# A change to a kernel

A Trainium2 kernel in raw Bass. Each change is traced through the code before it is run; then its result is given, and at the end why.

## The inputs

From the reference program:

~~~python
D_MODEL = 1024
BATCH = 1
SEQ = 256
DEPTH = 2
N_A = DEPTH // 2
N_B = DEPTH - N_A
D_FF = 2816
LRU_WIDTH = D_MODEL
LRU_BLOCKS = 4
LRU_BW = LRU_WIDTH // LRU_BLOCKS
CONV_W = 4
LRU_C = 8.0
N_HEADS = 16
HEAD_DIM = 64
D_ATTN = N_HEADS * HEAD_DIM
Q_BLOCK = 128
EPS = 1e-6
GRID_W = 64
CTX_LEN = 256
FOUR_GROUPS = 4
FOUR_GC = D_MODEL // 8
FOUR_WIDTH = FOUR_GROUPS * FOUR_GC
NA_HEADS = 8
NA_HEAD_DIM = D_MODEL // 16
NA_WIDTH = NA_HEADS * NA_HEAD_DIM
NA_WIN_ROWS = 8
NA_WIN_COLS = 16
POOL_SIZES = (2, 4, 8, 16)
POOL_GC = D_MODEL // len(POOL_SIZES)
MLP_HIDDEN = 4 * D_MODEL
N_MOD = 6
RMS_EPS = 1e-6
N_EVEN = (DEPTH + 1) // 2
N_ODD = DEPTH // 2
_drawn_inputs = setup_inputs
def setup_inputs(seed=0):
    out = dict(first_inputs(seed))
    for name, value in second_inputs(seed + 1).items():
        if name != "x":
            out[name + "_2"] = value
    return out
def setup_inputs(seed=0):
    import zlib
    import numpy as np
    out = dict(_drawn_inputs(seed))
    spreads = {}
    factors = {'ffn1_norm': 8.0,
     'mix_norm': 4.568,
     'a_b_r': 8.0,
     'a_b_i': 8.0,
     'kv_norm': 5.112,
     'k_norm': 8.0,
     'q_norm': 8.0,
     'ffn2_norm': 8.0,
     'norm1_g_2': 7.466,
     'norm2_g_2': 14.7,
     'q_norm_g_2': 24.853,
     'k_norm_g_2': 8.0,
     'rpb_2': 64.0,
     'pool_scale_2': 28.168}
    for name, (base, spread) in spreads.items():
        noise = np.random.default_rng([zlib.crc32(name.encode()), seed]).standard_normal(out[name].shape)
        drawn = base * np.exp(spread * noise) if base else spread * noise
        out[name] = __import__('jax').numpy.asarray(drawn.astype(out[name].dtype))
    for name, factor in factors.items():
        out[name] = (out[name] * factor).astype(out[name].dtype)
    return out
~~~

## The kernel

This version passes the check below. Parts that the changes do not touch are left out, as marked.

~~~python
from contextlib import ExitStack
import numpy as np
from concourse import bass, mybir
F32 = mybir.dt.float32
F32R = mybir.dt.float32r
ALU = mybir.AluOpType
ACT = mybir.ActivationFunctionType
AX_X = mybir.AxisListType.X
P = 128
D = 1024
T = 256
NC = D // P
# ... lines 13 to 27 left out
PHASES = [("ffn0", FFU), ("rec", 8), ("gate", 6), ("r", 2), ("i", 2), ("gate_end", 2), ("wout", 8), ("ffn1", FFU),
          ("k", 8), ("v", 8), ("ffn2", FFU), ("q", 8), ("wo", 8), ("ffn3", FFU),
          ("k2", 4), ("fq2", 8), ("v2", 4), ("four", 2), ("woe", 8), ("mlp0", 4 * MLS),
# ... lines 31 to 40 left out
    FF_ORDER += [("up", _j)] * 2 + [("mod", _j)] * MODS_AT[_j] + [("down", _j - 1)] * (_j > 0)
FF_ORDER += [("down", FFS - 1)]
assert len(FF_ORDER) == FFU and sum(MODS_AT) == 4 * MODG
def ff_at(kind, j):
    return FF_ORDER.index((kind, j))
MOD_COLS = [[4, 5, 0, 1, 6, 7], [8, 9, 2, 3, 10, 11], [0, 1, 2, 3, 4, 5], [6, 7, 8, 9, 10, 11]]
CTX_GROUPS = [2, 3]
MOD_UNIT = {}
for _f in range(4):
    _m = [n for n, (kind, _) in enumerate(FF_ORDER) if kind == "mod"]
    for _i, _p in enumerate(_m):
        MOD_UNIT[AT[f"ffn{_f}"] + _p] = (MODG * _f + _i // 4, _i % 4)
MOD_BACK = {}
for _c, (_g, _q) in MOD_UNIT.items():
    if _q:
        MOD_BACK[_c] = _c - max(c for c in MOD_UNIT if c < _c)
SPLIT = []
for _c in range(UNITS):
    SPLIT.append((SPLIT[-1] if SPLIT else 0) + (_c not in MOD_UNIT))
SMALL = ["ffn1_0", "ffn1_1", "mix_0", "mix_1", "kv", "ffn2_0", "ffn2_1", "n1_0", "n1_1", "n2_0", "n2_1",
         "cw0", "cw1", "cw2", "cw3", "cb", "br", "bi", "lam", "pscale"]
COL = {n: NC * i for i, n in enumerate(SMALL)}
COL["cond"] = NC * len(SMALL)
COL["bmod"] = COL["cond"] + 2 * NC
COL["kg"] = COL["bmod"] + 2 * NMOD * NC
COL["qg"], COL["qg2"], COL["kg2"] = COL["kg"] + 1, COL["kg"] + 2, COL["kg"] + 3
NSMALL = COL["kg"] + 4
CC = {"ident": 0, "ones": 128, "tri": 256, "headsum": 384, "stick": 512, "colmask": 896, "headbc": 960}
NCONST = CC["headbc"] + NC * P
NLATE = 1024 + 2 * P
STICK = T + P
TABW = 4 * 6 * HD
TY = {n: NC * i for i, n in enumerate(["cond", "cond2", "negabs", "e", "den", "q", "q2", "poly", "sp8", "nsp8", "relu",
                                       "G1", "Gc", "G2", "H1", "H2", "Gp", "s", "na", "na_rest"])}
OPS = {n: i for i, n in enumerate("ffn0 mix0 y ffn1 kv ffn2 mix1 att ffn3 even mixed mlp0 mlp1".split())}
ACC = {n: i for i, n in enumerate("ffn0 rec r i gate wout ffn1 k v ffn2 q wo ffn3 k2 fq2 v2 woe mlp0 pool mlp1".split())}
RD = {n: i for i, n in enumerate("ffn0 rec gate wout ffn1 k v ffn2 wo ffn3 k2 fq2 v2 woe mlp0 pool mlp1".split())}
NORMS = "start ffn0 wout ffn1 ctx ffn2 wo ffn3 woe mlp0 pool".split()
# ... lines 79 to 85 stand in the diff
HNP = {"k": 0, "qa": 4, "qb": 6, "q2": 8, "k2": 10}
HEAD_BANK = {"k": 0, "qa": 4, "qb": 4, "q2": 4, "k2": 5}
CTX_FROM = 10
ATT_PUMP = [AT["wo"] + 4, AT["wo"] + 6] + [AT["ffn3"] + _g for _g in range(6)]
STEPS = {"ffn0": 0, "ffn1": FFS, "ffn2": 2 * FFS, "ffn3": 3 * FFS, "mlp0": 4 * FFS, "mlp1": 4 * FFS + MLS}
class Signals:
    def __init__(self, sem):
        self.params_in = sem("params_in")
        self.consts_in = sem("consts_in")
        self.mixer_consts_in = sem("mixer_consts_in")
        self.x_in = sem("x_in")
        self.ctx_in = sem("ctx_in")
        self.late_in = sem("late_in")
        self.poolmat_in = sem("poolmat_in")
        self.out_done = sem("out_done")
        self.hi_ready = sem("hi_ready")
        self.lo_ready = sem("lo_ready")
        self.unit_used = sem("unit_used")
        self.operand_hi = sem("operand_hi")
        self.operand_ready = sem("operand_ready")
        self.acc_ready = sem("acc_ready")
# ... lines 107 to 112 stand in the diff
        self.root_ready = sem("root_ready")
        self.up_ready = sem("up_ready")
        self.up_scaled = sem("up_scaled")
        self.gated = sem("gated")
        self.relu_done = sem("relu_done")
        self.shift_hi = sem("shift_hi")
        self.shift_lo = sem("shift_lo")
        self.hid_f32 = sem("hid_f32")
        self.hid_hi_ready = sem("hid_hi_ready")
        self.hid_ready = sem("hid_ready")
        self.cond_silu = sem("cond_silu")
        self.mod_mac = sem("mod_mac")
        self.mod_summed = sem("mod_summed")
        self.mod_read = sem("mod_read")
        self.ctx_summed = sem("ctx_summed")
        self.ctx_read = sem("ctx_read")
        self.dve_chain = sem("dve_chain")
        self.lam_abs = sem("lam_abs")
        self.lam_exp = sem("lam_exp")
        self.lam_ready = sem("lam_ready")
        self.conv_first = sem("conv_first")
        self.conv_tap = sem("conv_tap")
        self.xc_hi = sem("xc_hi")
        self.xc_lo = sem("xc_lo")
        self.gelu_done = sem("gelu_done")
        self.gates_read = sem("gates_read")
        self.mixed_in = sem("mixed_in")
        self.lru_tanh = sem("lru_tanh")
        self.lru_decay = sem("lru_decay")
        self.lru_m2 = sem("lru_m2")
        self.lru_sqrt = sem("lru_sqrt")
        self.lru_y = sem("lru_y")
        self.head_sq = sem("head_sq")
        self.head_sum = sem("head_sum")
        self.head_ms = sem("head_ms")
        self.head_root = sem("head_root")
        self.head_rs = sem("head_rs")
# ... lines 150 to 193 left out
def build(nc, stream, x_in, ctx_in, small, consts, late, poolmat, tab, out):
    with ExitStack() as es:
# ... lines 196 to 211 left out
        buf = [sb(f"buf{n}", 2048) for n in range(5)]
# ... lines 213 to 249 left out
        def half(b):
            return slice(b * 512, (b + 1) * 512)
        def bank2(b):
            return psum[:, b, :].rearrange("p (k t) -> p k t", k=2)
        def over2(row):
            return row.unsqueeze(1).broadcast_to([P, 2, T])
        def sem(name):
            return es.enter_context(nc.semaphore(name))
        S = Signals(sem)
        raw_landed = [sem(f"raw_landed{n}") for n in range(RING // 2)]
        tab_in = [sem(f"tab_in{n}") for n in range(2)]
        block = es.enter_context(nc.Block())
        @block.sync
        def _(sp):
            sp.dma_start(prm[:, :], small).then_inc(S.params_in, 16)
            def load(pair, src, i=0):
                slot = pair % (RING // 2)
                sp.dma_start(raw[:, 2 * slot * UNIT:2 * (slot + 1) * UNIT], src).then_inc(raw_landed[slot], 16)
            for pair in range(RING // 2):
                load(pair, stream[pair])
                if pair == 0:
                    sp.dma_start(x_t[:, :], x_in).then_inc(S.x_in, 16)
                if pair == 1:
                    sp.dma_start(cst[:, 0:CC["tri"]], consts[:, 0:CC["tri"]]).then_inc(S.consts_in, 16)
            with sp.Fori(1, UNITS // RING) as i:
                for slot in range(RING // 2):
                    sp.wait_ge(S.lo_ready, RING * i + 2 * slot + 2 - RING)
                    load(slot, stream[i * (RING // 2) + slot])
            sp.wait_ge(S.out_done, 4 * 16)
        @block.gpsimd
        def _(pool):
            gp = nc.gpsimd
            def sum_squares(n):
                m = POOL_SUMS[NORMS[n]]
                for b in range(1, 4):
                    pool.wait_ge(S.sq_ready, 4 * n + b + 1)
                    if b > 1:
                        pool.wait_ge(S.pool_sum, 3 * m + b - 1)
# ... lines 288 to 294 stand in the diff
                if name == "ctx":
                    pool.dma_start(buf[3][:, :], ctx_in).then_inc(S.ctx_in, 16)
                if name == "woe":
                    pool.wait_ge(S.acc_ready, 4 * ACC["ffn3"] + 4)
                    pool.dma_start(buf5[:, 0:NLATE], late).then_inc(S.late_in, 16)
                    pool.wait_ge(S.v2_turned, 4)
                    pool.dma_start(buf[2][:, 0:TABW], tab[0]).then_inc(tab_in[0], 16)
                    pool.wait_ge(S.mixed_lo, 4)
                    pool.dma_start(buf[4][:, 0:TABW], tab[1]).then_inc(tab_in[1], 16)
# ... lines 304 to 310 stand in the diff
            sc = nc.scalar
            nxt = [0]
            def split_hi(c):
                if c in MOD_UNIT:
                    return
                slot = c % RING
                act.wait_ge(raw_landed[slot // 2], 16 * (c // RING + 1))
                before = [n for n in range(c - RING, -1, -RING) if n not in MOD_UNIT]
                if before:
                    act.wait_ge(S.unit_used, SPLIT[before[0]] + 1)
                u = slice(slot * UNIT, (slot + 1) * UNIT)
                sc.activation(w_hi[:, u], raw[:, u], ACT.Copy).then_inc(S.hi_ready, 1)
            def pump_to(last):
                while nxt[0] <= min(last, UNITS - 1):
                    split_hi(nxt[0])
                    nxt[0] += 1
            def x_updated(name, b):
                if name == "start":
                    act.wait_ge(S.x_in, 16)
                    act.wait_ge(S.params_in, 16)
                else:
                    act.wait_ge(S.acc_read, 4 * RD[name] + b + 1)
            def square(n, src, b):
                if b == 0 and n:
                    act.wait_ge(S.ms_psum, n)
                sc.activation(buf[4][:, half(b)], src[:, half(b)], ACT.Square).then_inc(S.sq_ready, 1)
            def root(name):
                act.wait_ge(S.ms_ready, NRM[name] + 1)
                sc.activation(root_t[:, 0:T], ms[:, 0:T], ACT.Sqrt).then_inc(S.root_ready, 1)
            def gain_operand(gain, name, norm=True, early=0):
                for b in range(4):
                    x_updated(name, b)
                    for k in (2 * b, 2 * b + 1):
                        sc.activation(u_hi[:, k, 0:T], x[:, k, :], ACT.Identity, scale=col(gain, k))\
                          .then_inc(S.operand_hi, 1)
                    if norm:
                        square(NRM[name], x_t, b)
                pump_to(early - 1)
                if norm and name in ROOTS:
                    root(name)
            def norm_only(name, early=0):
                for b in range(4):
                    x_updated(name, b)
                    square(NRM[name], x_t, b)
# ... lines 355 to 384 left out
            def mlp_operand(name, gain, b):
# ... lines 386 to 388 left out
                square(NRM[name], x_t, b)
# ... lines 390 to 404 left out
            def head_norm(name, t, pieces, w):
                for b in range(pieces):
                    act.wait_ge(S.acc_read, 4 * RD["fq2" if name == "q2" else name] + b + 1 + (2 if name == "q2" else 0))
                    sc.activation(buf[4][:, half(b)], t[:, half(b)], ACT.Square).then_inc(S.head_sq, 1)
# ... lines 409 to 441 left out
            pump_to(AT["wout"] - 1)
            r, ig, tn = ck(buf[2]), ck(buf[3]), ck(buf[4])
            def gate_sigmoid(dst, bias, name):
                for k in range(NC):
                    act.wait_ge(S.acc_ready, 4 * ACC[name] + k // 2 + 1)
# ... lines 447 to 450 left out
            act.wait_ge(S.ms_psum, NRM["ffn0"] + 1)
# ... lines 452 to 454 left out
            pump_to(AT["wout"] + 1)
# ... lines 456 to 459 left out
            def mult_root(b):
                act.wait_ge(S.lru_m2, b + 1)
                sc.activation(buf[4][:, half(b)], buf[4][:, half(b)], ACT.Sqrt).then_inc(S.lru_sqrt, 1)
            def gelu(b):
                act.wait_ge(S.acc_read, 4 * RD["gate"] + b + 1)
                sc.activation(buf[1][:, half(b)], buf[1][:, half(b)], ACT.Gelu_apprx_tanh).then_inc(S.gelu_done, 1)
# ... lines 466 to 476 left out
            pump_to(AT["wout"] + 3)
# ... lines 478 to 480 left out
            pump_to(AT["wout"] + 5)
# ... lines 482 to 484 left out
            gain_operand("ffn2_0", "wout", early=AT["ffn1"] + 4)
# ... lines 486 to 488 left out
            act.wait_ge(S.ms_psum, NRM["ffn1"] + 1)
# ... lines 490 to 492 left out
            act.wait_ge(S.acc_ready, 4 * ACC["v"] + 4)
# ... lines 494 to 496 left out
            for b in range(4):
                square(NRM["ctx"], buf[3], b)
            pump_to(AT["ffn2"] + 3)
            act.wait_ge(S.ms_ready, NRM["ctx"] + 1)
# ... lines 501 to 504 left out
            act.wait_ge(S.ms_psum, NRM["ffn2"] + 1)
            def q_square(b):
                act.wait_ge(S.acc_ready, 4 * ACC["q"] + b + 1)
# ... lines 508 to 548 left out
            act.wait_ge(S.ms_psum, NRM["ffn3"] + 1)
# ... lines 550 to 555 left out
            for qt in range(2):
# ... lines 557 to 559 left out
                sc.activation(buf[4][:, half(qt)], psum[:, 6 + qt, :], ACT.Copy).then_inc(S.f_out, 1)
            for kt in range(4):
                act.wait_ge(S.v2_turned, kt + 1)
                sc.activation(buf[3][:, half(kt)], psum[:, kt, :], ACT.Copy).then_inc(S.v2_out, 1)
# ... lines 564 to 596 left out
            for n in range(16):
# ... lines 598 to 600 left out
                if n < 5:
                    pump_to(AT["woe"] + n)
# ... lines 603 to 607 left out
            for b in range(4):
                mlp_operand("woe", "G2", b)
            pump_to(AT["mlp0"] + AHEAD + 1)
            root("woe")
# ... lines 612 to 615 left out
            for step in range(7):
# ... lines 617 to 620 left out
                if 1 <= step < 5:
                    g = step - 1
                    act.wait_ge(S.pool_turned, g + 1)
                    sc.activation(buf[1][:, half(g)], psum[:, 4 + g, :], ACT.Copy).then_inc(S.pool_tok, 1)
# ... lines 625 to 634 left out
            for b in range(4):
                act.wait_ge(S.acc_read, 4 * RD["mlp1"] + b + 1)
                act.dma_start(out[:, half(b)], x_t[:, half(b)]).then_inc(S.out_done, 16)
        @block.vector
        def _(dve):
# ... lines 640 to 642 left out
            def link(ins):
                chain[0] += 1
                ins.then_inc(S.dve_chain, 1)
                dve.wait_ge(S.dve_chain, chain[0])
# ... lines 647 to 654 left out
            def accumulate(acc, w, k, which):
# ... lines 656 to 658 left out
                return ve.scalar_tensor_tensor(acc, w, c, acc, ALU.mult, ALU.add)
# ... lines 660 to 662 left out
            def modulate(c, g, q):
# ... lines 664 to 671 left out
                ctx = f < 2 and idx in CTX_GROUPS
                if ctx and q == 0 and f == 1:
                    dve.wait_ge(S.ctx_summed, 1)
                n = CTX_GROUPS.index(idx) if ctx else None
# ... lines 676 to 680 left out
                if ctx:
                    mac_done(accumulate(ctx_acc[n], w[0], 2 * q, 1))
                dve.wait_ge(S.mod_mac, first)
                ins = accumulate(mod_acc[idx == 1], w[1], 2 * q + 1, 0)
                if ctx:
                    mac_done(ins)
                    dve.wait_ge(S.mod_mac, first + 1)
                    ins = accumulate(ctx_acc[n], w[1], 2 * q + 1, 1)
                ins.then_inc(S.lo_ready, 1)
            def pump_to(last):
                while nxt[0] <= min(last, UNITS - 1):
                    split_lo(nxt[0])
                    nxt[0] += 1
            def acc_ready(name, b):
                dve.wait_ge(S.acc_ready, 4 * ACC[name] + b + 1)
            def inverse_root(m, r, y):
                link(ve.reciprocal(y, r))
                link(ve.scalar_tensor_tensor(r, y, -0.5, m, ALU.mult, ALU.mult))
                link(ve.tensor_tensor(r, r, y, ALU.mult))
                return ve.scalar_tensor_tensor(y, r, 1.5, y, ALU.add, ALU.mult)
            def rms(name):
                n = NRM[name]
                dve.wait_ge(S.ms_psum, n + 1)
                ve.tensor_scalar(ms[:, 0:T], psum[:, NORM_BANK.get(name, 7), 0:T], 1.0 / D, EPS, ALU.mult, ALU.add)\
                  .then_inc(S.ms_ready, 1)
                dve.wait_ge(S.root_ready, ROOTS[name] + 1)
                link(inverse_root(ms[:, 0:T], root_t[:, 0:T], rstd[:, :]))
            def update_x(name, coef=None, banks=range(4)):
                for b in banks:
                    acc_ready(name, b)
                    if coef is None or isinstance(coef, float):
                        ins = ve.scalar_tensor_tensor(x_t[:, half(b)], psum[:, b, :], coef or 1.0, x_t[:, half(b)],
                                                      ALU.mult, ALU.add)
                    else:
                        for k in (2 * b, 2 * b + 1):
                            ins = ve.scalar_tensor_tensor(x[:, k, :], bank2(b)[:, k % 2, :], coef(k), x[:, k, :],
                                                          ALU.mult, ALU.add)
                    ins.then_inc(S.acc_read, 1)
            def gain_operand_lo(op, gain, first=0, end=NC):
                for k in range(first, end):
# ... lines 721 to 726 stand in the diff
                        acc_ready(name, b)
                        ve.scalar_tensor_tensor(x_t[:, half(b)], psum[:, b, :], coef, x_t[:, half(b)],
                                                ALU.mult, ALU.add).then_inc(S.acc_read, 1)
                    if b:
                        for k in (2 * b - 2, 2 * b - 1):
# ... lines 732 to 737 stand in the diff
                                 u_hif[:, :, T:TS], ALU.subtract).then_inc(S.shift_lo, 1)
            def mlp_operand(op, gain, b):
                for k in (2 * b, 2 * b + 1):
                    dve.wait_ge(S.operand_hi, NC * OPS[op] + k + 1)
                    ve.scalar_tensor_tensor(u_lo[:, k, 0:T], x[:, k, :], ty(gain, k), u_hif[:, k, 0:T],
                                            ALU.mult, ALU.subtract).then_inc(S.operand_ready, 1)
            def normed_operand(op, gain, shift):
                v = ck(buf[3])
                for b in range(5):
                    if b < 4:
                        for k in (2 * b, 2 * b + 1):
                            ve.scalar_tensor_tensor(v[:, k, :], x[:, k, :], gain(k), rstd[:, :], ALU.mult, ALU.mult)\
                              .then_inc(S.full_ready, 1)
                    if b:
                        for k in (2 * b - 2, 2 * b - 1):
                            dve.wait_ge(S.operand_hi, NC * OPS[op] + k + 1)
                            ve.scalar_tensor_tensor(u_lo[:, k, 0:T], v[:, k, :], shift(k), u_hif[:, k, 0:T],
                                                    ALU.add, ALU.subtract).then_inc(S.operand_ready, 1)
            def swiglu(name):
                c0, h0 = AT[name], STEPS[name]
                def hidden(j):
                    par = j % 2
                    dve.wait_ge(S.up_ready, h0 + j + 1)
                    ve.tensor_tensor(t2.rearrange("p (k t) -> p k t", k=2), bank2(4 + par), over2(rstd[:, :]),
                                     ALU.mult).then_inc(S.up_scaled, 1)
                    dve.wait_ge(S.gated, h0 + j + 1)
                    ve.tensor_tensor(h32[:, 0:T], sil, t2[:, T:2 * T], ALU.mult).then_inc(S.hid_f32, 1)
                    dve.wait_ge(S.hid_hi_ready, h0 + j + 1)
                    ve.tensor_tensor(hid_lo[:, par, 0:T], h32[:, 0:T], hid_hif[:, par, 0:T], ALU.subtract)\
                      .then_inc(S.hid_ready, 1)
                pump_to(c0 + ff_at("down", 0) - 1)
                for j in range(FFS - 2):
                    hidden(j)
                    pump_to(c0 + ff_at("down", j + 1) - 1)
                    if j in MOD_READ:
                        read_modulation(MODG * int(name[3]) + MOD_READ.index(j))
                    if name == "ffn2" and CTX_FROM <= j <= CTX_FROM + NC:
                        context_operand(j - CTX_FROM)
# ... lines 776 to 779 left out
            def context_operand(k):
# ... lines 781 to 784 left out
                if k:
                    dve.wait_ge(S.ctx_hi, k)
                    ve.scalar_tensor_tensor(u_lo[:, k - 1, T:2 * T], cx[:, k - 1, :], part(0, 0, k - 1, 1),
                                            u_hif[:, k - 1, T:2 * T], ALU.add, ALU.subtract).then_inc(S.ctx_lo, 1)
            MOD_READ = [4, 6, 8, 12, 16]
            def read_modulation(g):
                l, at = g // (2 * MODG), 4 * MOD_COLS[g // MODG][g % MODG]
                dve.wait_ge(S.mod_summed, g + 1)
                ve.tensor_tensor(mod[:, l, at:at + 4, 0], psum[:, 6, 0:8].rearrange("p (m t) -> p m t", t=2)[:, :, 0],
                                 prm[:, COL["bmod"] + 48 * l + at:COL["bmod"] + 48 * l + at + 4], ALU.add)\
                  .then_inc(S.mod_read, 1)
            def read_context_modulation(f):
                dve.wait_ge(S.ctx_summed, f + 1)
                for n, idx in enumerate(CTX_GROUPS):
                    at = 4 * MOD_COLS[f][idx]
                    ins = ve.tensor_tensor(mod[:, 0, at:at + 4, 1],
                                           psum[:, 6, 8 + 8 * n:16 + 8 * n].rearrange("p (m t) -> p m t", t=2)[:, :, 0],
                                           prm[:, COL["bmod"] + at:COL["bmod"] + at + 4], ALU.add)
# ... lines 803 to 806 left out
                    dve.wait_ge(S.ctx_read, 2)
            def scale_gain(dst, l, n, gain, c=0):
                link(ve.scalar_tensor_tensor(ty(dst, n=NC), part(l, n, c=c), 1.0, col(gain, n=NC), ALU.add, ALU.mult))
            def sqrelu(name):
                c0, h0 = AT[name], STEPS[name]
                assert nxt[0] == c0 + AHEAD + 2
                last = min(c0 + 4 * MLS - 2 + AHEAD, UNITS)
                def hidden(j):
                    par = j % 2
                    dve.wait_ge(S.up_ready, h0 + j + 1)
                    ve.tensor_copy(ty("s", n=2).unsqueeze(2), psum[:, 4 + 2 * par:6 + 2 * par, T:T + 1])
                    ve.tensor_tensor(t2.rearrange("p (k t) -> p k t", k=2), psum[:, 4 + 2 * par:6 + 2 * par, 0:T],
                                     over2(rstd[:, :]), ALU.mult).then_inc(S.up_scaled, 1)
                    dve.wait_ge(S.relu_done, h0 - STEPS["mlp0"] + j + 1)
                    ve.tensor_tensor(h32, t2, t2, ALU.mult).then_inc(S.hid_f32, 1)
                    dve.wait_ge(S.hid_hi_ready, h0 + j + 1)
                    ve.tensor_tensor(hid_lo[:, par, :], h32, hid_hif[:, par, :], ALU.subtract).then_inc(S.hid_ready, 1)
                for j in range(MLS):
                    hidden(j)
                    pump_to(min(c0 + 4 * j + 5 + AHEAD, last - 1))
            def head_norm(name, t, chunks, w, gain, b0, between=lambda: None):
                n = HN[name]
                dve.wait_ge(S.head_sum, n + 1)
                ve.tensor_scalar(ms[0:16, 0:w], psum[0:16, HEAD_BANK[name], 0:w], 1.0 / HD, EPS, ALU.mult, ALU.add)\
                  .then_inc(S.head_ms, 1)
                dve.wait_ge(S.head_root, n + 1)
                inverse_root(ms[0:16, 0:w], root_t[0:16, 0:w], head_rs[0:16, 0:w]).then_inc(S.head_rs, 1)
                between()
                for b in range(chunks * w // 512):
                    dve.wait_ge(S.head_bc, HNP[name] + b + 1)
                    ve.scalar_tensor_tensor(t[:, half(b)], t[:, half(b)], col(gain), psum[:, b0 + b, :],
                                            ALU.mult, ALU.mult).then_inc(S.normed, 1)
            dve.wait_ge(S.params_in, 16)
            link(ve.tensor_scalar(ty("relu", n=NC), col("lam", n=NC), -1.0, 0.0, ALU.mult, ALU.max))
            link(ve.tensor_scalar(ty("q", n=NC), col("lam", n=NC), 0.0, None, ALU.max))
            link(ve.tensor_tensor(ty("negabs", n=NC), ty("relu", n=NC), ty("q", n=NC), ALU.add))
            ve.tensor_scalar(ty("negabs", n=NC), ty("negabs", n=NC), -1.0, None, ALU.mult).then_inc(S.lam_abs, 1)
            pump_to(1)
# ... lines 845 to 850 stand in the diff
            update_and_operand("ffn0", "mix0", "mix_0", 0.5)
            read_context_modulation(0)
            link(ve.memset(pad[:, :, 0:CONV - 1], 0.0))
            pump_to(AT["rec"] + AHEAD - 1)
            rms("ffn0")
            pump_to(AT["rec"] + 7 + 3)
            dve.wait_ge(S.lam_exp, 1)
            e, den, q, q2, poly = (ty(n, n=NC) for n in ("e", "den", "q", "q2", "poly"))
            link(ve.tensor_scalar(den, e, 2.0, None, ALU.add))
            link(ve.reciprocal(den, den))
            link(ve.tensor_tensor(q, e, den, ALU.mult))
            link(ve.tensor_tensor(q2, q, q, ALU.mult))
            link(ve.tensor_scalar(poly, q2, 1.0 / 15, None, ALU.mult))
            for m in (13, 11, 9, 7, 5, 3):
                link(ve.scalar_tensor_tensor(poly, poly, 1.0 / m, q2, ALU.add, ALU.mult))
            link(ve.scalar_tensor_tensor(poly, poly, 1.0, q, ALU.add, ALU.mult))
            link(ve.scalar_tensor_tensor(poly, poly, 2.0, ty("relu", n=NC), ALU.mult, ALU.add))
            ve.tensor_scalar(ty("sp8", n=NC), poly, 8.0, None, ALU.mult).then_inc(S.lam_ready, 1)
            ve.tensor_scalar(ty("nsp8", n=NC), poly, -8.0, None, ALU.mult).then_inc(S.lam_ready, 1)
            for b in range(4):
                acc_ready("rec", b)
                ve.tensor_tensor(pad[:, 2 * b:2 * b + 2, CONV - 1:], bank2(b), over2(rstd[:, :]), ALU.mult)\
                  .then_inc(S.acc_read, 1)
            pump_to(AT["gate"] + 3)
            xc = ck(buf[0])
            def xc_lo(b):
                dve.wait_ge(S.xc_hi, b + 1)
                ve.tensor_tensor(u_lo[:, 2 * b:2 * b + 2, T:2 * T], xc[:, 2 * b:2 * b + 2, :],
                                 u_hif[:, 2 * b:2 * b + 2, T:2 * T], ALU.subtract).then_inc(S.xc_lo, 1)
            for b in range(4):
                base = 2 * (CONV - 1) * b
                for tap in range(1, CONV):
                    for kk in range(2):
                        if tap == 1:
                            dve.wait_ge(S.conv_first, 2 * b + kk + 1)
                        else:
                            dve.wait_ge(S.conv_tap, base + 2 * (tap - 2) + kk + 1)
                        k = 2 * b + kk
                        ve.scalar_tensor_tensor(xc[:, k, :], pad[:, k, tap:tap + T], col(f"cw{tap}", k), xc[:, k, :],
                                                ALU.mult, ALU.add).then_inc(S.conv_tap, 1)
# ... lines 891 to 894 left out
            pump_to(AT["wout"] + 1)
            for b in range(4):
                dve.wait_ge(S.gates_read, NC + 2 * b + 2)
                ve.tensor_tensor(buf[3][:, half(b)], buf[3][:, half(b)], buf[0][:, half(b)], ALU.mult)\
                  .then_inc(S.mixed_in, 1)
            def mult_square(b):
                dve.wait_ge(S.lru_decay, 2 * b + 2)
                dve.wait_ge(S.mixed_in, b + 1)
                link(ve.tensor_tensor(buf[0][:, half(b)], buf[2][:, half(b)], buf[2][:, half(b)], ALU.mult))
                ve.scalar_tensor_tensor(buf[4][:, half(b)], buf[0][:, half(b)], 1.0, buf[4][:, half(b)],
                                        ALU.add, ALU.mult).then_inc(S.lru_m2, 1)
            def read_gate(b):
                acc_ready("gate", b)
# ... lines 908 to 910 left out
            def recur(b):
                dve.wait_ge(S.lru_sqrt, b + 1)
                link(ve.tensor_tensor(buf[3][:, half(b)], buf[3][:, half(b)], buf[4][:, half(b)], ALU.mult))
                for k in (2 * b, 2 * b + 1):
                    ins = ve.tensor_tensor_scan(hs[:, k, :], a[:, k, :], ck(buf[3])[:, k, :], 0.0, ALU.mult, ALU.add)
                link(ins)
            def y_full(b):
                dve.wait_ge(S.gelu_done, b + 1)
                ve.tensor_tensor(buf[1][:, half(b)], buf[0][:, half(b)], buf[1][:, half(b)], ALU.mult)\
# ... lines 920 to 937 left out
            pump_to(AT["wout"] + 3)
            recur(2)
            y_full(2)
            pump_to(AT["wout"] + 5)
# ... lines 942 to 946 left out
            update_and_operand("wout", "ffn1", "ffn2_0", 1.0)
            pump_to(AT["ffn1"] + 3)
            rms("wout")
# ... lines 950 to 958 left out
            for b in range(4):
                acc_ready("k", b)
# ... lines 961 to 964 left out
            for b in range(4):
                acc_ready("v", b)
# ... lines 967 to 969 left out
            for b in range(4):
                dve.wait_ge(S.v_turned, b + 1)
                ve.tensor_copy(buf[2][:, half(b)], psum[:, b, :]).then_inc(S.v_out, 1)
            pump_to(AT["ffn2"] + 3)
            dve.wait_ge(S.ms_psum, NRM["ctx"] + 1)
            ve.tensor_scalar(ms[:, T:2 * T], psum[:, 7, 0:T], 1.0 / D, EPS, ALU.mult, ALU.add).then_inc(S.ms_ready, 1)
            dve.wait_ge(S.root_ready, ROOTS["ctx"] + 1)
            rc = head_rs[:, T:2 * T]
            link(inverse_root(ms[:, T:2 * T], root_t[:, T:2 * T], rc))
# ... lines 979 to 981 left out
            dve.wait_ge(S.ms_psum, NRM["ffn2"] + 1)
            ve.tensor_scalar(eps_ms, psum[:, 7, 0:T], EPS / D, EPS * EPS, ALU.mult, ALU.add).then_inc(S.ms_ready, 1)
            pump_to(AT["q"] + 7)
            def q_mean(name):
                dve.wait_ge(S.head_sum, HN[name] + 1)
                dve.wait_ge(S.ms_ready, NRM["ffn2"] + 1)
                ve.scalar_tensor_tensor(q_ms[0:16, :], psum[0:16, HEAD_BANK[name], 0:T], 1.0 / HD, eps_ms[0:16, :],
                                        ALU.mult, ALU.add).then_inc(S.head_ms, 1)
# ... lines 990 to 992 left out
            def q_normed(name, b, spread):
                dve.wait_ge(S.head_bc, HNP[name] + b % 2 + 1)
                ve.scalar_tensor_tensor(buf[0][:, half(b)], buf[0][:, half(b)], col("qg"), psum[:, spread, :],
                                        ALU.mult, ALU.mult).then_inc(S.normed, 1)
            def q_read(b):
                dve.wait_ge(S.head_sq, HNP["qa"] + b + 1)
                link(ve.tensor_copy(buf[0][:, half(b)], psum[:, b, :]))
# ... lines 1000 to 1010 left out
            def mask_scores(g):
# ... lines 1012 to 1016 left out
                ve.scalar_tensor_tensor(by_head(z_slots[g % 4]), psum[:, 6:8, 0:STICK], HD ** -0.5,
                                        stick.unsqueeze(1).broadcast_to([P, 2, STICK]), ALU.mult, ALU.add)\
                  .then_inc(S.z_masked, 1)
            def softplus(g):
                dve.wait_ge(S.l_ready, g + 1)
                d = sp_slots[g % 3]
                ve.scalar_tensor_tensor(d, z_slots[g % 4], 0.0, d, ALU.max, ALU.add).then_inc(S.sp_ready, 1)
# ... lines 1024 to 1061 left out
            link(ve.tensor_tensor(ty("Gp", n=NC), part(1, 2), col("pscale", n=NC), ALU.mult))
            pump_to(AT["fq2"] + 1 + 2)
            for b in range(4):
                acc_ready("k2", b)
                ve.tensor_copy(buf[1][:, half(b)], psum[:, 4 + b, :]).then_inc(S.acc_read, 1)
            pump_to(AT["v2"] + 2)
            for b in range(4):
                acc_ready("fq2", b)
                ve.tensor_copy(buf[0][:, half(b)], psum[:, b, :]).then_inc(S.acc_read, 1)
# ... lines 1071 to 1073 left out
            for b in range(4):
                acc_ready("v2", b)
                ve.tensor_copy(buf[2][:, half(b)], psum[:, b, :]).then_inc(S.acc_read, 1)
            head_norm("k2", buf[1], 4, 512, "kg2", 0, between=lambda: pump_to(AT["four"] + 1))
            tabs = [buf[2], buf[4]]
            def mask_table(n):
                dve.wait_ge(tab_in[n], 16)
                w = tabs[n][:, 0:TABW].rearrange("p (e c) -> p e c", c=HD)
                ve.tensor_tensor(w, w, colmask.unsqueeze(1).broadcast_to([P, TABW // HD, HD]), ALU.add)\
# ... lines 1083 to 1092 left out
            def na_scores(n):
# ... lines 1094 to 1098 left out
                if h % 4 == 0:
                    dve.wait_ge(S.tab_ready, h // 4 + 1)
                at = (h % 4) * 6 * HD + (2 - 2 * qt) * HD
                ve.scalar_tensor_tensor(s[:, 0:T], psum[:, z, 0:T], HD ** -0.5, tabs[h // 4][:, at:at + T],
                                        ALU.mult, ALU.add)
                ve.tensor_scalar(s[:, T:2 * T], psum[:, z, T:2 * T], HD ** -0.5, None, ALU.mult)\
                  .then_inc(S.na_s, 1)
                dve.wait_ge(S.na_s, n + 1)
                a = 4 * (n % 4)
                link(ve.tensor_reduce(ty("na", a), s, AX_X, ALU.max))
                ve.tensor_scalar(ty("na", a + 1), ty("na", a), -1.0, None, ALU.mult).then_inc(S.na_max, 1)
            def na_normalise(n):
                s, a = na_slots[n % 4], 4 * (n % 4)
                dve.wait_ge(S.na_e, n + 1)
                link(ve.reciprocal(ty("na", a + 3), ty("na", a + 2)))
                ve.tensor_scalar(s, s, ty("na", a + 3), None, ALU.mult).then_inc(S.na_p, 1)
            def na_lo(m):
                dve.wait_ge(S.operand_hi, NC * OPS["mixed"] + 4 + m + 1)
                ve.tensor_tensor(u_lo[:, 4 + m, 0:T], psum[:, 4 + m % 2, 0:T], u_hif[:, 4 + m, 0:T],
                                 ALU.subtract).then_inc(S.operand_ready, 1)
            na_scores(0)
            na_scores(1)
            for n in range(16):
                if n < 14:
                    na_scores(n + 2)
                na_normalise(n)
                if 1 <= n < 6:
                    pump_to(AT["woe"] + n - 1)
                if n == 3:
                    mask_table(1)
                if n % 4 == 1 and n > 4:
                    na_lo(n // 4 - 1)
            na_lo(3)
            pump_to(AT["mlp0"] + AHEAD - 1)
            shift_operand(0)
            for b in range(5):
                if b < 4:
# ... lines 1136 to 1141 stand in the diff
            update_x("mlp0", lambda k: part(0, 5, k))
            rms("mlp0")
            shift_operand(1)
            for k in range(NC):
                ve.scalar_tensor_tensor(ck(buf[3])[:, k, :], x[:, k, :], ty("H1", k), rstd[:, :], ALU.mult, ALU.mult)\
                  .then_inc(S.pool_norm, 1)
            for g in range(5):
                if g < 4:
                    dve.wait_ge(S.pooled_hi, g + 1)
                    ve.tensor_tensor(u_lo[:, 2 * g:2 * g + 2, 0:T], bank2(4 + g), u_hif[:, 2 * g:2 * g + 2, 0:T],
                                     ALU.subtract).then_inc(S.pooled_lo, 1)
                if g:
                    update_x("pool", lambda k: ty("Gp", k), [g - 1])
# ... lines 1155 to 1161 stand in the diff
            update_x("mlp1", lambda k: part(1, 5, k))
        @block.tensor
        def _(pe):
            te = nc.tensor
            def unit_ready(c, i=0):
                pe.wait_ge(S.lo_ready, RING * i + c + 1)
            def operand(name, k):
                pe.wait_ge(S.operand_ready, NC * OPS[name] + k + 1)
            def read(name, b):
                pe.wait_ge(S.acc_read, 4 * RD[name] + b + 1)
            def norm_sum(name):
                n = NRM[name]
                if name in PE_SUMS:
                    for k in range(NC):
                        pe.wait_ge(S.sq_ready, 4 * n + k // 2 + 1)
                        ins = te.matmul(psum[:, NORM_BANK.get(name, 7), 0:T], ones, buf[4][:, k * T:(k + 1) * T], start=k == 0,
# ... lines 1178 to 1184 stand in the diff
            def product(dst, c, at, hi, lo, first, last, begins=None):
                w = slice((c % RING) * UNIT + at, (c % RING) * UNIT + at + P)
                ins = te.matmul(dst, w_hi[:, w], hi, start=first, stop=False, skip_group_check=True)
                if begun[0] != c if begins is None else begins:
                    ins.then_inc(S.unit_used, 1)
                    begun[0] = c
                te.matmul(dst, w_hi[:, w], lo, start=False, stop=False, skip_group_check=True)
                return te.matmul(dst, w_lo[:, w], hi, start=False, stop=last, skip_group_check=True)
            begun = [-1]
            def all_k(c, i, dst, op=None, w=T):
                unit_ready(c, i)
                for k in range(NC):
                    if op:
                        operand(op, k)
                    ins = product(dst, c, k * P, u_hi[:, k, 0:w], u_lo[:, k, 0:w], k == 0, k == NC - 1)
                return ins
            def by_chunk(c, op, dsts, done):
                unit_ready(c + len(dsts) - 1)
                for k in range(NC):
                    operand(op, k)
                    for s in range(len(dsts)):
                        ins = product(dsts[s], c + s, k * P, u_hi[:, k, 0:T], u_lo[:, k, 0:T],
                                      k == 0 and s % 2 == 0, k == NC - 1, begins=k == (NC - 1 if s else 0))
                        if k == NC - 1 and s % 2:
                            ins.then_inc(done, 1)
                begun[0] = c + len(dsts) - 1
            def one_k(c, i, hi, lo, b0, first, last, free=None):
                unit_ready(c, i)
                for n in range(NC):
                    if free and n % 2 == 0:
                        free(n // 2)
                    ins = product(bank2(b0 + n // 2)[:, n % 2, :], c, n * P, hi, lo, first and n % 2 == 0, last)
                    if last and n % 2:
                        ins.then_inc(S.acc_ready, 1)
            def project(name, op, b0, free=None, hooks={}, first=0, end=NC, unit0=None):
                for k in range(first, end):
                    operand(op, k)
                    one_k((AT[name] if unit0 is None else unit0) + k - first, 0, u_hi[:, k, 0:T], u_lo[:, k, 0:T], b0, k == 0, k == NC - 1,
# ... lines 1223 to 1225 left out
            def diagonal_block(name, n, b0, t0):
# ... lines 1227 to 1234 left out
                ins.then_inc(S.acc_ready, 1)
# ... lines 1236 to 1258 left out
            def swiglu(name, norm):
# ... lines 1260 to 1265 left out
                pe.wait_ge(S.ms_ready, NRM[norm] + 1)
# ... lines 1267 to 1282 left out
            def sqrelu(name, norm):
# ... lines 1284 to 1297 left out
                pe.wait_ge(S.ms_ready, NRM[norm] + 1)
# ... lines 1299 to 1329 left out
            pe.wait_ge(S.ms_ready, NRM["ffn0"] + 1)
# ... lines 1331 to 1347 left out
            project("wout", "y", 0)
            swiglu("ffn1", "wout")
# ... lines 1350 to 1354 left out
            pe.wait_ge(S.ms_ready, NRM["ffn1"] + 1)
# ... lines 1356 to 1366 left out
            swiglu("ffn2", "ctx")
            qb = [bank2(m // 2)[:, m % 2, :] for m in range(NC)]
            by_chunk(AT["q"], "mix1", qb[:4], S.acc_ready)
            norm_sum("ffn2")
            for m in range(4, NC):
# ... lines 1372 to 1375 left out
                if m % 2:
                    ins.then_inc(S.acc_ready, 1)
# ... lines 1378 to 1380 left out
            head_spread("qa", 4, T, 6, lambda b: pe.wait_ge(S.ms_ready, NRM["ffn2"] + 1))
# ... lines 1382 to 1405 left out
            def attend(g):
                pe.wait_ge(S.w_ready, g + 1)
                for part_, (v0, at, end) in enumerate(((0, 0, T), (D, T, STICK))):
# ... lines 1409 to 1414 left out
            def out_products(k, blocks):
                c = AT["wo"] + k
                unit_ready(c)
                for n in blocks:
                    ins = product(bank2(n // 2)[:, n % 2, :], c, n * P, u_hi[:, k, 0:T], u_lo[:, k, 0:T],
                                  k == 0 and n % 2 == 0, k == NC - 1)
                    if k == NC - 1 and n % 2:
                        ins.then_inc(S.acc_ready, 1)
# ... lines 1423 to 1455 left out
            for k in range(NC):
                operand("even", k)
                for n in range(4):
                    ins = product(psum[:, 4 + n, 0:T], AT["k2"] + k // 2, ((k % 2) * 4 + n) * P, u_hi[:, k, 0:T],
                                  u_lo[:, k, 0:T], False, k == NC - 1)
                    if k == NC - 1:
                        ins.then_inc(S.acc_ready, 1)
            pe.wait_ge(S.ms_ready, NRM["ffn3"] + 1)
            project("fq2", "even", 0)
            for k in range(NC):
# ... lines 1466 to 1468 left out
                for n in range(4):
# ... lines 1470 to 1473 left out
                    if k == NC - 1:
                        ins.then_inc(S.acc_ready, 1)
# ... lines 1476 to 1566 left out
            project("woe", "mixed", 0)
            sqrelu("mlp0", "woe")
            norm_sum("mlp0")
            for step in range(6):
                if step < 4:
                    g = step
                    pe.wait_ge(S.pool_u, 2 * g + 2)
                    if g == 3:
                        pe.wait_ge(S.ms_ready, NRM["mlp0"] + 1)
# ... lines 1576 to 1598 left out
def weight_stream(w):
# ... lines 1600 to 1609 left out
    for f, (w13, w2) in enumerate([("ffn1_w13", "ffn1_w2"), ("ffn2_w13", "ffn2_w2")] * 2):
# ... lines 1611 to 1619 left out
    for m, name in enumerate(["mlp0", "mlp1"]):
# ... lines 1621 to 1631 left out
    whole = {"rec": a_in[:, D:], "wout": w["a_w_out"][0], "k": w_kv[:, :D], "v": w_kv[:, D:],
             "wo": w["b_w_o"][0], "fq2": w_even[:, :D], "woe": w["w_out_even_2"][0]}
# ... lines 1634 to 1645 left out
def small_params(w):
# ... lines 1647 to 1651 left out
    for n, v in enumerate(vectors):
# ... lines 1653 to 1661 left out
def shape_constants():
# ... lines 1663 to 1667 left out
    for m in range(NC):
        for half in range(2):
            h = 2 * m + half
            cst[HD * half:HD * (half + 1), CC["headsum"] + 16 * m + h] = 1.0
            cst[h, CC["headbc"] + P * m + HD * half:CC["headbc"] + P * m + HD * (half + 1)] = 1.0
# ... lines 1673 to 1721 left out
~~~

## The check

Each version is built for the chip and then run in the instruction-level simulator with its race detector on. The run must end, and the outputs must be finite and agree with the reference within bounds. A version can fail by a data race, a semaphore race, a deadlock, NaN or inf, wrong values, a read of memory that it has not written, or a refusal by the build. The simulator fills memory that was never written with NaN and refuses most reads of bytes that still belong to an earlier tile.

## Change 1, to the kernel above

~~~diff
--- before.py
+++ after.py
@@ -79,7 +79,8 @@
 NRM = {n: i for i, n in enumerate(NORMS)}
 NORM_BANK = {"ffn3": 0}
 PE_SUMS = ["ffn3", "mlp0"]
-POOL_SUMS = {n: i for i, n in enumerate(n for n in NORMS if n not in PE_SUMS)}
+POOL_SUMS = {"ctx": 0}
+DVE_SUMS = {n: i for i, n in enumerate(n for n in NORMS if n not in PE_SUMS and n not in POOL_SUMS)}
 ROOTS = {n: i for i, n in enumerate(n for n in NORMS if n != "ffn2")}
 TS = T + 2
 HN = {"k": 0, "qa": 1, "qb": 2, "q2": 3, "k2": 4}
@@ -107,6 +108,7 @@
         self.acc_read = sem("acc_read")
         self.sq_ready = sem("sq_ready")
         self.pool_sum = sem("pool_sum")
+        self.ctx_ssq = sem("ctx_ssq")
         self.ssq_ready = sem("ssq_ready")
         self.ms_psum = sem("ms_psum")
         self.ms_ready = sem("ms_ready")
@@ -288,7 +290,7 @@
                     a = buf[4][:, half(0)]
                     gp.tensor_tensor(a, a, buf[4][:, half(b)], ALU.add).then_inc(S.pool_sum, 1)
                 pool.wait_ge(S.pool_sum, 3 * m + 3)
-                gp.tensor_tensor(buf[4][:, 0:T], buf[4][:, 0:T], buf[4][:, T:2 * T], ALU.add).then_inc(S.ssq_ready, 1)
+                gp.tensor_tensor(buf[4][:, 0:T], buf[4][:, 0:T], buf[4][:, T:2 * T], ALU.add).then_inc(S.ctx_ssq, 1)
             pool.wait_ge(S.hi_ready, 4)
             pool.dma_start(cst[:, CC["tri"]:], consts[:, CC["tri"]:]).then_inc(S.mixer_consts_in, 16)
             for n, name in enumerate(NORMS):
@@ -304,7 +306,7 @@
                 if name == "mlp0":
                     pool.wait_ge(S.na_s, 16)
                     pool.dma_start(buf[2][:, :], poolmat).then_inc(S.poolmat_in, 16)
-                if name not in PE_SUMS:
+                if name in POOL_SUMS:
                     sum_squares(n)
         @block.scalar
         def _(act):
@@ -721,6 +723,13 @@
                     dve.wait_ge(S.operand_hi, NC * OPS[op] + k + 1)
                     ve.scalar_tensor_tensor(u_lo[:, k, 0:T], x[:, k, :], col(gain, k), u_hif[:, k, 0:T],
                                             ALU.mult, ALU.subtract).then_inc(S.operand_ready, 1)
+            def add_squares(name, b):
+                dve.wait_ge(S.sq_ready, 4 * NRM[name] + b + 1)
+                if b:
+                    a = buf[4][:, half(0)]
+                    link(ve.tensor_tensor(a, a, buf[4][:, half(b)], ALU.add))
+                if b == 3:
+                    ve.tensor_tensor(buf[4][:, 0:T], buf[4][:, 0:T], buf[4][:, T:2 * T], ALU.add).then_inc(S.ssq_ready, 1)
             def update_and_operand(name, op, gain, coef):
                 for b in range(5):
                     if b < 4:
@@ -732,6 +741,7 @@
                             dve.wait_ge(S.operand_hi, NC * OPS[op] + k + 1)
                             ve.scalar_tensor_tensor(u_lo[:, k, 0:T], x[:, k, :], col(gain, k), u_hif[:, k, 0:T],
                                                     ALU.mult, ALU.subtract).then_inc(S.operand_ready, 1)
+                        add_squares(name, b - 1)
             def shift_operand(l):
                 dve.wait_ge(S.shift_hi, l + 1)
                 ve.tensor_tensor(u_lo[:, :, T:TS], part(l, 3).unsqueeze(2).broadcast_to([P, NC, 2]),
@@ -845,6 +855,8 @@
             gain_operand_lo("ffn0", "ffn1_0", 0, 4)
             pump_to(3)
             gain_operand_lo("ffn0", "ffn1_0", 4)
+            for b in range(4):
+                add_squares("start", b)
             pump_to(ff_at("down", 0) - 1)
             rms("start")
             swiglu("ffn0")
@@ -1136,6 +1148,7 @@
                     update_x("woe", lambda k: part(0, 2, k), [b])
                 if b:
                     mlp_operand("mlp0", "G2", b - 1)
+                    add_squares("woe", b - 1)
             pump_to(AT["mlp0"] + AHEAD + 1)
             rms("woe")
             sqrelu("mlp0")
@@ -1155,7 +1168,9 @@
                     pump_to(AT["mlp1"] + min(g + 2, 5))
                 if g > 1:
                     mlp_operand("mlp1", "H2", g - 2)
+                    add_squares("pool", g - 2)
             mlp_operand("mlp1", "H2", 3)
+            add_squares("pool", 3)
             pump_to(AT["mlp1"] + AHEAD + 1)
             rms("pool")
             sqrelu("mlp1")
@@ -1178,7 +1193,10 @@
                                         stop=k == NC - 1)
                     ins.then_inc(S.ms_psum, 1)
                     return
-                pe.wait_ge(S.ssq_ready, POOL_SUMS[name] + 1)
+                if name in POOL_SUMS:
+                    pe.wait_ge(S.ctx_ssq, 1)
+                else:
+                    pe.wait_ge(S.ssq_ready, DVE_SUMS[name] + 1)
                 if n == 0:
                     pe.wait_ge(S.consts_in, 16)
                 te.matmul(psum[:, 7, 0:T], ones, buf[4][:, 0:T], start=True, stop=True).then_inc(S.ms_psum, 1)
~~~

### Trace

1. The hunks in order.
- Tables: `POOL_SUMS` shrinks to `{"ctx": 0}`. `DVE_SUMS` becomes start 0, ffn0 1, wout 2, ffn1 3, ffn2 4, wo 5, woe 6, pool 7.
- `Signals`: a new semaphore `ctx_ssq`.
- `sum_squares` on GpSimd: the last add over `buf[4]` increments `ctx_ssq` instead of `ssq_ready`.
- GpSimd loop over `NORMS`: `sum_squares(n)` runs only for `name in POOL_SUMS`, that is n = 4.
- `add_squares` on VectorE: adds the halves of `buf[4]`, using `dve_chain` and `ssq_ready`.
- `update_and_operand`: calls `add_squares(name, b - 1)`.
- The start norm: four `add_squares("start", b)` before `pump_to(ff_at("down", 0) - 1)`.
- The woe loop and the pool-norm loop: calls after `mlp_operand`.
- TensorE `norm_sum`: waits `ctx_ssq` >= 1 for ctx, otherwise `ssq_ready` >= `DVE_SUMS[name] + 1`. The matmul into bank 7 is unchanged.

2. Count of `sum_squares` for ctx. With n = 4 and m = 0, the waits are `sq_ready` >= 18, 19, 20. The adds raise `pool_sum` to 1, 2, 3, with waits 1 (b=2), 2 (b=3), then `3 * m + 3` = 3. The last add raises `ctx_ssq` to 1, and TensorE waits for 1. The counts agree.

3. Does `add_squares` order its own reads and writes? At b=0 it only waits for `sq_ready` 4n+1. At b=1 it waits for 4n+2, adds half 1 into half 0, and `link` waits until that add has completed. b=2 and b=3 do the same. The final add of `[0:T]` and `[T:2T]` therefore reads settled data and increments `ssq_ready` once. The Trainium skill's VectorE page says that same-engine read-after-write needs a semaphore; `link` supplies `dve.wait_ge(S.dve_chain, chain[0])`. Both inputs are fp32 SBUF operands starting at partition 0, which is legal. This closes.

4. Can the next norm's square overwrite `buf[4]` too early? `square` at b == 0 has `act.wait_ge(S.ms_psum, n)`. The matmul that raises `ms_psum` waited for `ssq_ready`, so the sums and the read are complete. Closed.

5. Can VectorE wait for a square that depends on a later VectorE instruction? In `update_and_operand`, trip b=1 updates block 1, forms the low operand of block 0 and waits for `sq_ready` 4n+1. ScalarE's `gain_operand` needs only `acc_read` for block 0 before its activations and `square`, apart from `ms_psum` of the previous norm, whose `rms` stands earlier in VectorE's program for ffn0 and wout. At b=4 the wait is for square 3, whose `acc_read` was raised at b=3. No cycle shows here. ScalarE's start sequence and the callers for ffn1, ffn2 and wo are left out.

6. The woe and pool-norm loops. For woe, n=8: block b-1 is updated before `add_squares("woe", b - 1)`, and `mlp_operand` on ScalarE ends with `square`. For pool, n=10: at g=2 the call is for block 0, updated at g=1; g=3 and g=4 take blocks 1 and 2, and the trailing call takes block 3. Each square is requested once. The final `ssq_ready` value for pool is 8 = 7+1 if the unseen callers supply ffn1, ffn2 and wo.

7. Which other work on the GpSimd queue relied on the removed calls? The loop body visible in full is:
`for n, name in enumerate(NORMS):`
`if name == "ctx":`
`pool.dma_start(buf[3][:, :], ctx_in).then_inc(S.ctx_in, 16)`.
Before the change, trips 0 to 3 (start, ffn0, wout, ffn1) each ran `sum_squares`. The last of them waited for `sq_ready` >= 4*3+4 = 16. The DMA could be issued only after ffn1's four squares. The DMA itself has no wait.
After the change, trips 0 to 3 match no printed branch and issue nothing. The queue does `pool.wait_ge(S.hi_ready, 4)`, the mixer constants' DMA, and then at n=4 the `ctx_in` DMA at once. The load into all 2048 columns of `buf[3]` is now ordered only after four weight units have been split, near the start of ffn0.

8. Does another engine touch `buf[3]` between the start and ffn1? ScalarE has `r, ig, tn = ck(buf[2]), ck(buf[3]), ck(buf[4])` for the gates. VectorE prints
`ve.tensor_tensor(buf[3][:, half(b)], buf[3][:, half(b)], buf[0][:, half(b)], ALU.mult)` with `mixed_in`, after `dve.wait_ge(S.gates_read, NC + 2 * b + 2)`, that is 10, 12, 14, 16.
`recur` also has `link(ve.tensor_tensor(buf[3][:, half(b)], buf[3][:, half(b)], buf[4][:, half(b)], ALU.mult))`. All of this precedes `update_and_operand("wout", ...)`. So `buf[3]` is written and read in the recurrent block after the new issue point of the DMA.

9. Could a left-out wait on `ctx_in` order the DMA before those accesses? In the passing code `ctx_in` rose only after ffn1's squares had been made. Those depend through `acc_read` on ffn1's products, and these on wout's, which use `y`, which comes from the `buf[3]` recurrence. A wait on `ctx_in` ahead of the recurrence would have hung the passing version. The diff adds no wait on `ctx_in`. Hence none stands between the DMA and the gate or `mixed_in` accesses.

10. Does any other event order them? The mixer constants' semaphore belongs to an earlier DMA, and the skill's DMA page says two DMAs through one engine or queue are not ordered in completion. Ahead of the recurrence, the `ctx_in` increment is the only completion signal of this load. The DMA write of `buf[3]` is thus unordered with the VectorE multiply in place and `recur`, on every schedule.

11. Consequence if the DMA lands early: gate data overwrites the context before `square(NRM["ctx"], buf[3], b)`, and no reload exists. The values would then be wrong as well, but that shows in the output, after the unordered pair.

12. The remaining GpSimd DMAs. In the woe trip the `late` load waits `acc_ready` for ffn3. `tab[0]` waits `v2_turned` 4 and `tab[1]` waits `mixed_lo` 4. These stand behind ctx's `sum_squares` too. In the mlp0 trip `poolmat` waits `na_s` 16. They carry waits of their own, so the exposed transfer is the ctx load.

13. Weighing. The sums, counts and operands of the moved reduction hold where they are printed. The removed Pool waits were also the only guard on the context load into `buf[3]`. That load now runs unordered against the recurrent block's reads and writes of the same bytes. This is met in the first third of the run on every schedule, ahead of the wrong values that would also follow. The forecast is a data race on `buf[3]`.

Verdict before the run: it fails with a data race (chance of passing: 3 in 100).

### Result

The version failed with a data race.

~~~text
RaceCondition: Single-core race (core 0)
WRITE(buf3) without proper synchronization with prior op WRITE(buf3) that updates ctx_in to 16, but this WRITE only waited on ctx_in >= 0. The prior op is SDMA packets on SWDGE queue 0 (qPoolDynamic) engines 0,1,2,3,4,5,6,7,8,9,10,11,12,13,14,15 (#1 on engine 0).
Prior Instruction I-111 :  PL DMACopy out=[dt.float32@buf3_set:[[2048, 128], [1, 2048]]] in=[dt.float32@ctx_in_set:[[2048, 128], [1, 2048]]] queue=qPoolDynamic mode=Copy oob_is_err=True cce_op=AluOpType.bypass single_packet=False ant_dge_precooked=False  update:S[ctx_in]+=16
Current Instruction I-569 : ACT Activation wait:S[acc_ready]>=13 out=[dt.float32@buf3_set:[[2048, 128], [1, 256]]] in=[dt.float32@psum_set:[[4096, 128], [1, 256]], dt.float32@prm_set+136:[[276, 128], [1, 1]], 1, 0] func=ActivationFunctionType.Sigmoid  update:S[gates_read]++1
~~~

## Trying a fix

Steps 7 and 8 found it. I-111 is the `ctx_in` load into `buf3`, no longer held behind `sq_ready` >= 16. I-569 is the ScalarE gate Sigmoid, waiting `acc_ready` >= 13 and writing `buf3` without any `ctx_in` count. Restore that wait, and likewise the lost 36 before `poolmat`.

~~~diff
--- before.py
+++ after.py
@@ -296,4 +296,5 @@
             for n, name in enumerate(NORMS):
                 if name == "ctx":
+                    pool.wait_ge(S.sq_ready, 4 * n)
                     pool.dma_start(buf[3][:, :], ctx_in).then_inc(S.ctx_in, 16)
                 if name == "woe":
@@ -305,4 +306,5 @@
                     pool.dma_start(buf[4][:, 0:TABW], tab[1]).then_inc(tab_in[1], 16)
                 if name == "mlp0":
+                    pool.wait_ge(S.sq_ready, 4 * n)
                     pool.wait_ge(S.na_s, 16)
                     pool.dma_start(buf[2][:, :], poolmat).then_inc(S.poolmat_in, 16)
~~~

At ctx, 4 * n is 16, so the load again follows ffn1's squares and the recurrent work they depend on. At mlp0 it is 36, woe's squares, which need neither load. ScalarE raises `sq_ready` in order, so later increments follow the counted ones. The remaining risk is a second fault in the moved sums: the callers for ffn1, ffn2 and wo are left out, and a missing one would deadlock TensorE. The printed counts make passing likely. Chance of passing: 82 in 100.

The patched version passed the check.

The run confirms that `sq_ready` >= 16 cures the race on `buf[3]` and that no second fault follows in the simulator; the patched version was not run on a chip. The load gives up its earlier issue. The `poolmat` wait may be more order than needed. In the forecast, "which need neither load" is false for ctx: `swiglu("ffn2", "ctx")` lies before woe's squares. That load is issued earlier, so no cycle arises.

## Why change 1 failed

The deciding rule comes from the message and the Trainium skill's DMA page: where the completion count is a load's only completion signal, only the full count shows that its data has landed, so a compute access to its buffer must be ordered either after that count or before the load is issued. Here the context must outlive the gate data in `buf[3]`, so the load must be issued after the last use of that data. Before the change, the Pool queue's waits for ffn1's squares supplied that. A chip would be harmed: a load that lands early is overwritten by gate data, and one that lands late spoils the recurrence. The chip case is not run.

The trace in hindsight. Steps 7 to 9 decided it. Step 10 names VectorE accesses where the message's first pair is a ScalarE write. Step 4 is false in "The matmul that raises `ms_psum` waited for `ssq_ready`": for ctx it waits for `ctx_ssq`, for ffn3 and mlp0 for `sq_ready`; its closing still holds. Step 5 left the unseen callers open; the patched version's pass settles that they do not deadlock in the simulator. Step 7's "The loop body visible in full is" is loose, since the `woe`, `mlp0` and `sum_squares` branches are printed too; its conclusion holds. Step 12 passes over the wait for `sq_ready` >= 36 that `poolmat` lost. Step 13's "first third of the run" was a guess. The wrong values of step 11 were not observed.

To carry over. When work is moved off a queue, list each later DMA on that queue, above all those with no wait of their own, and check which waits of the removed work kept it behind the last use of its destination buffer.
